# A change to a kernel

A Trainium2 kernel in raw Bass. Each change is traced through the code before it is run; then its result is given, and at the end why.

## The inputs

From the reference program:

~~~python
D_MODEL = 1024
BATCH = 1
SEQ = 512
DEPTH = 1
MLA_HEADS = 8
MLA_NOPE = 64
MLA_ROPE = 32
MLA_QK = MLA_NOPE + MLA_ROPE
MLA_V = 64
Q_LORA = 256
KV_LORA = 128
ROPE_THETA = 10000.0
Q_BLOCK = 128
RWKV_HEADS = 8
RWKV_HEAD = 64
RWKV_WIDTH = RWKV_HEADS * RWKV_HEAD
DECAY_LORA = 64
AAA_LORA = 64
GATE_LORA = 128
RWKV_SLAB = 3 * RWKV_WIDTH + DECAY_LORA + AAA_LORA + GATE_LORA
GN_EPS = 64e-5
IN_SIZES = (Q_LORA, KV_LORA, MLA_ROPE, RWKV_SLAB, D_MODEL, D_MODEL)
D_IN = sum(IN_SIZES)
N_EXPERTS = 32
TOP_K = 4
D_FF = D_MODEL
SWIGLU_LIMIT = 7.0
SWIGLU_ALPHA = 1.702
EXPERT_BLOCK = 128
NORM_EPS = 1e-6
kernel_name = 'hybrid_mla_rwkv7_moe_adaln'
~~~

The reference program's inputs, by name, type and shape:

~~~text
x: float32 [1, 512, 1024]
c: float32 [1, 1024]
positions: int32 [1, 512]
ada_w: float32 [1, 1024, 6144]
ada_b: float32 [1, 6144]
norm_mix_w: float32 [1, 1024]
norm_ffn_w: float32 [1, 1024]
w_in: float32 [1, 1024, 4256]
q_a_norm_w: float32 [1, 256]
w_q_up: float32 [1, 256, 768]
kv_a_norm_w: float32 [1, 128]
w_kv_up: float32 [1, 128, 1024]
q_norm_w: float32 [1, 96]
k_norm_w: float32 [1, 96]
w_o_mla: float32 [1, 512, 1024]
rwkv_mu: float32 [1, 1792]
rwkv_w0: float32 [1, 512]
rwkv_w2: float32 [1, 64, 512]
rwkv_a0: float32 [1, 512]
rwkv_a2: float32 [1, 64, 512]
rwkv_g2: float32 [1, 128, 512]
rwkv_k_k: float32 [1, 512]
rwkv_k_a: float32 [1, 512]
rwkv_r_k: float32 [1, 8, 64]
rwkv_ln_w: float32 [1, 512]
rwkv_ln_b: float32 [1, 512]
rwkv_w_o: float32 [1, 512, 1024]
w_out: float32 [1, 1024, 1024]
w_router: float32 [1, 1024, 32]
b_router: float32 [1, 32]
w_gate_up: float32 [1, 32, 1024, 2048]
b_gate_up: float32 [1, 32, 2048]
w_down: float32 [1, 32, 1024, 1024]
b_down: float32 [1, 32, 1024]
~~~

## The kernel

This version passes the check below. Parts that the changes do not touch are left out, as marked.

~~~python
import math
from contextlib import ExitStack
import concourse.bass as bass
from concourse import mybir
F32 = mybir.dt.float32
F32R = mybir.dt.float32r
BF16 = mybir.dt.bfloat16
I32 = mybir.dt.int32
U32 = mybir.dt.uint32
ALU = mybir.AluOpType
ACT = mybir.ActivationFunctionType
AX_X = mybir.AxisListType.X
P = 128
SEQ, D = 512, 1024
SBUF_END = 229344
NT, KD = SEQ // P, D // P
HEADS, NOPE, ROPE, DV = 8, 64, 32, 64
QK = NOPE + ROPE
# ... lines 19 to 21 left out
FT = WIDTH // P
# ... lines 23 to 28 left out
N_EXP, TOP_K, D_FF = 32, 4, 1024
# ... lines 30 to 37 left out
O_AHEAD = 3
# ... lines 39 to 46 left out
class Steps:
    def __init__(self, sem, names):
        self.sem, self.value, self.count = sem, {n: i + 1 for i, n in enumerate(names)}, 0
# ... lines 50 to 54 left out
    def at(self, name):
        return self.sem, self.value[name]
# ... lines 57 to 88 left out
    chunk, at = (OA, OB)[j // KD], slice(P * (j % KD), P * (j % KD) + P)
    return slot(g, chunk)[:, :, at], g.o_hi[:, j % O_AHEAD, :, :], low_slot(g, chunk)[:, :, at]
def branch_hi(g, sc, j):
    raw, hi, _ = branch_piece(g, j)
    return sc.copy(hi, raw)
def branch_lo(g, ve, j):
    raw, hi, lo = branch_piece(g, j)
# ... lines 96 to 110 left out
        mm = te.matmul(out[STRIP * c:STRIP * c + STRIP, :], g.cond[:, k, :], w[:, 512 * c:512 * c + 512], start=(k == 0), stop=(k == KD - 1))
# ... lines 112 to 114 left out
def phase_adaln(nc, g):
    a = g.a
    with ExitStack() as ctx:
# ... lines 118 to 125 left out
        vec = g.steps(ctx, "a_vec", ["rows", "zero", "cols", "cond", "rstd", "mod", "mcol", "gain", "w_hi"] + names("hh{}", KD) + ["w_lo"] + names("hl{}", KD))
        act = g.steps(ctx, "a_act", ["sig", "sq0", "sq1", "sq2", "sq3", "std"] + names("xn{}", NT) + names("h{}", KD))
        pe = g.steps(ctx, "a_pe", ["rows"] + names("k{}", 6) + names("t{}", HALF_K) + ["k6", "k7", "mcol"] + names("t{}", KD)[HALF_K:])
        ps = g.ps
# ... lines 130 to 132 left out
        def turned(k):
            return ps[FIRST + k % HALF_K][:, :]
# ... lines 135 to 158 left out
        def _(sc):
# ... lines 160 to 167 left out
            def small(dst, src):
                sc.dma_start(dst, src).then_inc(g.small_in, 16)
# ... lines 170 to 179 left out
            for t in range(NT):
                if t:
                    sc.wait_ge(*act.at(f"sq{t - 1}"))
                sc.activation(unused, g.x[:, t, :], ACT.Square, accum_out=g.ss[:, t:t + 1]).then_inc(*act(f"sq{t}"))
            sc.wait_ge(*act.at(f"sq{NT - 1}"))
            sc.wait_ge(g.eps_ready, 1)
            sc.activation(g.rstd[:, :], g.ss[:, :], ACT.Sqrt, bias=g.eps[:, 0:1], scale=1.0 / D).then_inc(*act("std"))
            sc.wait_ge(*vec.at("rstd"))
            for t in range(NT):
                sc.activation(xn[:, t, :], g.x[:, t, :], ACT.Copy, scale=g.rstd[:, t:t + 1]).then_inc(*act(f"xn{t}"))
            sc.wait_ge(*vec.at("gain"))
            for k in ks:
                sc.wait_ge(*pe.at(f"t{k}"))
                sc.activation(g.h32[:, k, :], turned(k), ACT.Identity, bias=g.mod1_cols[:, k:k + 1], scale=g.gain[:, k:k + 1]).then_inc(*act(f"h{k}"))
        @block.vector
        def _(ve):
# ... lines 196 to 205 left out
            ve.reciprocal(g.rstd[:, :], g.rstd[:, :]).then_inc(*vec("rstd"))
# ... lines 207 to 227 left out
        def _(te):
            def keep_busy(n):
                for _ in range(n):
                    te.matmul(ps[0][:, 0:P], g.ones[:, :], g.ones[:, :], start=True, stop=True)
# ... lines 232 to 241 left out
            te.transpose(ps[COLS][:, 0:N_ROWS], g.stage[:, :], g.ident[0:N_ROWS, 0:N_ROWS]).then_inc(*pe("rows"))
# ... lines 243 to 284 left out
        for at in (slice(0, 64), slice(64, P)):
# ... lines 286 to 317 left out
    for dst, n, cm in ((g.iota_row, P, 0), (g.iota_part, 1, 1)):
# ... lines 319 to 321 left out
def phase_project(nc, g):
    with ExitStack() as ctx:
# ... lines 324 to 337 left out
        outs = ["l0", "l1"] + [f"r{i}" for i in f4] + [f"k{i}" for i in f4] + ["ss"] + [f"{x}{i}" for i in f4 for x in ("zw", "za")]
# ... lines 339 to 341 left out
        pe_names = ["l0", "l1"]
# ... lines 343 to 356 left out
        vec = g.steps(ctx, "b_vec", ["not_mu", "w0", "w1", "w2", "l0", "l1"] + [x for i in f4 for x in (f"r{i}", f"w{i + 3}")] + ["late0"]
                      + [x for i in f4 for x in [f"k{i}", f"kk0{i}"] + ([f"w{i + 7}"])] + ["late1", "gain2"] + decay_names(0) + decay_names(1)
                      + ["nm", "rn", "w11", "v0"] + names("kk{}", 4) + forms(0) + ["wm"] + forms(1) + ["v1"] + decay_names(2) + forms(2) + ["v2", "v3"]
                      + decay_names(3) + forms(3) + names("bv{}", 4))
        block = ctx.enter_context(nc.Block())
        bank = {n: g.ps[j % BANKS] for j, n in enumerate(outs)}
# ... lines 363 to 389 left out
        def _(te):
# ... lines 391 to 400 left out
            def feature(name, chunk, i):
                n = tiles.index(name)
                te.wait_ge(*vec.at(f"w{n}"))
                hi, lo = g.w_hi[:, n % 3, :, :], low_slot(g, chunk)[:, :, P * i:P * i + P]
# ... lines 405 to 459 left out
        def _(sc):
            def own(name):
                dst, mu = token[name]
                sc.wait_ge(*pe.at(name))
                sc.activation(dst, bank[name][:, :], ACT.Copy, scale=g.not_mu[:, mu:mu + 1]).then_inc(*act(name))
# ... lines 465 to 494 left out
            for i in f4:
                sc.wait_ge(*pe.at(f"zw{i}"))
                sc.activation(sw[:, i, :], bank[f"zw{i}"][:, :], ACT.Sigmoid, bias=g.col("w0", i)).then_inc(*act(f"zw{i}"))
                sc.wait_ge(*pe.at(f"za{i}"))
                sc.activation(al[:, i, :], bank[f"za{i}"][:, :], ACT.Sigmoid, bias=g.col("a0", i)).then_inc(*act(f"za{i}"))
            split_hi(11)
            def exponentials(i):
                j = i % 2
                sc.wait_ge(*vec.at(f"L{i}"))
                sc.activation(ew[:, j, :], csum[:, j, :], ACT.Exp).then_inc(*act(f"ew{i}"))
                sc.wait_ge(*vec.at(f"Lp{i}"))
                sc.activation(sw[:, i, :], sw[:, i, :], ACT.Exp).then_inc(*act(f"ep{i}"))
                sc.activation(csum[:, j, :], csum[:, j, :], ACT.Exp, scale=-1.0).then_inc(*act(f"ei{i}"))
# ... lines 508 to 530 left out
        def _(ve):
# ... lines 532 to 537 left out
            def shift(name):
                dst, mu = token[name]
                ve.wait_ge(*act.at(name))
                ve.scalar_tensor_tensor(dst[:, 1:SEQ], bank[name][:, 0:SEQ - 1], g.col("mu", mu), dst[:, 1:SEQ], ALU.mult, ALU.add).then_inc(*vec(name))
# ... lines 542 to 574 left out
            def formed(i):
# ... lines 576 to 583 left out
                split = lambda x: x.rearrange("p (t n) -> p t n", t=NT)
                ve.wait_ge(*act.at(f"ew{i}"))
                ve.tensor_tensor(g.AR[:, i, :, 1, :], split(r), split(ew[:, j, :]), ALU.mult).then_inc(*vec(f"R{i}"))
                ve.wait_ge(*act.at(f"ep{i}"))
                ve.scalar_tensor_tensor(g.AR[:, i, :, 0, :], split(b), -1.0, split(sw[:, i, :]), ALU.mult, ALU.mult).then_inc(*vec(f"A{i}"))
# ... lines 589 to 600 left out
            ve.reciprocal(g.rn[:, :], g.rn[:, :]).then_inc(*vec("rn"))
# ... lines 602 to 620 left out
def phase_rwkv(nc, g):
    with ExitStack() as ctx:
# ... lines 623 to 634 left out
        X = [by_unit(g.v[:, f, :]) for f in fts]
# ... lines 636 to 653 left out
        turned = [["tab0", "tab1"], ["tab2", "tab3"], ["kc0", "kc1"], ["kc2", "kc3"], ["kd0", "kd1"], ["sv", "kr"], []]
# ... lines 655 to 684 left out
        vec = g.steps(ctx, "c_vec", vec_names)
        block = ctx.enter_context(nc.Block())
        ps = g.ps
# ... lines 688 to 709 left out
        def _(te):
# ... lines 711 to 728 left out
            for t in range(NT):
                for f in fts:
                    te.wait_ge(*(act.at(f"tm{f}{t - 2}") if t >= 2 else vec.at(f"gm{f}1{t}")))
                    cols = slice(P * t, P * t + P)
                    for i, src in enumerate((g.v[:, f, cols], g.Bt[:, f, cols], g.Kt[:, f, cols], g.AR[:, f, t, 0, :])):
                        mm = te.transpose(bank(f, t % 2)[:, P * i:P * i + P], src, g.ident[:, :])
# ... lines 735 to 771 left out
            for f in fts:
                te.wait_ge(*act.at(f"y1{f}1"))
                for t in range(NT):
                    for i in range(3):
                        for hh in pair:
                            u, cols = NT * hh + t, slice(64 * hh, 64 * hh + 64)
# ... lines 778 to 786 left out
            for f in fts:
                te.wait_ge(*vec.at(f"r{f}1"))
                te.wait_ge(*act.at(f"y0_{f}1"))
                for t in range(NT):
                    for i in range(3):
                        for hh in pair:
                            u, cols = NT * hh + t, slice(64 * hh, 64 * hh + 64)
# ... lines 794 to 803 left out
            for c in range(NCH):
                at = slice(64 * (c % 2), 64 * (c % 2) + 64)
# ... lines 806 to 828 left out
            for j in range(3):
                for t in range(NT):
                    mm = te.transpose(ps[j][:, P * t:P * t + P], g.mla_in[:, t, P * j:P * j + P], g.ident[:, :])
                mm.then_inc(*pe(f"ct{j}"))
            te.wait_ge(*vec.at("rs"))
            for r in range(NT):
                if r:
                    te.wait_ge(*pe.at(f"rs{r - 1}"))
                for t in range(NT):
                    f, at = (t + r) % FT, slice(STRIP * t, STRIP * t + HEADS)
                    mm = te.matmul(ps[4 + f][:, P * t:P * t + P], g.from_head[at, f, :], g.inv_dev[at, :], start=True, stop=True)
                mm.then_inc(*pe(f"rs{r}"))
        @block.gpsimd
        def _(po):
            def masked(l, f):
                mask = g.level_mask[:, l:l + 1, :].broadcast_to([P, UNITS, 64])
# ... lines 845 to 849 left out
            for f in fts:
                po.wait_ge(*pe.at(f"tm{f}3"))
                po.wait_ge(*pool.at(f"off{f}0"))
                eye = g.eye64[:, :].unsqueeze(1).broadcast_to([P, UNITS, 64])
# ... lines 854 to 862 left out
        def _(sc):
# ... lines 864 to 867 left out
            def whole(name, f, dst):
                sc.wait_ge(*pe.at(name))
                sc.copy(dst[:, f, :], bank(f, 0)[:, :]).then_inc(*act(name))
            for f in fts:
                whole(f"tr{f}", f, g.Kt)
            for l in LEVELS:
                for f in fts:
                    whole(f"xx{f}{l}", f, g.v)
                if l < 5:
                    t = l - 1
                    sc.activation(g.junk[:, t, 0:Q_LORA], g.mla_in[:, t, 0:Q_LORA], ACT.Square, accum_out=g.ss2[:, 0, t:t + 1]).then_inc(*act(f"sqq{t}"))
                    sc.activation(g.junk[:, t, Q_LORA:], g.mla_in[:, t, Q_LORA:Q_LORA + KV_LORA], ACT.Square, accum_out=g.ss2[:, 1, t:t + 1]).then_inc(*act(f"sqk{t}"))
                    sc.activation(g.bv[:, t, :], g.bv[:, t, :], ACT.Identity, bias=g.col("ln_b", t)).then_inc(*act(f"lb{t}"))
# ... lines 881 to 892 left out
            sc.activation(g.trig, g.turns, ACT.Sin).then_inc(*act("sin"))
            sc.wait_ge(*vec.at("vs1"))
            sc.activation(root_kv, inv2, ACT.Sqrt).then_inc(*act("rkv"))
            for f in fts:
                sc.wait_ge(*pool.at(f"bg{f}"))
                sc.activation(g.gate[:, f, :], g.gate[:, f, :], ACT.Copy, scale=g.col("ln_w", f)).then_inc(*act(f"gw{f}"))
# ... lines 899 to 904 left out
            sc.activation(g.inv_dev[:, :], ps[4][:, 0:P], ACT.Sqrt, bias=g.eps[:, 1:2], scale=1.0 / DV).then_inc(*act("std"))
            for j in range(3):
                sc.wait_ge(*pe.at(f"ct{j}"))
                w = g.col("q_a_norm_w", j) if j < 2 else g.col("kv_a_norm_w")
                sc.activation(g.cT[:, j, :], ps[j][:, :], ACT.Copy, scale=w).then_inc(*act(f"ct{j}"))
        @block.vector
        def _(ve):
            mask = g.gram_mask[:, :, :].rearrange("p a n -> p (a n)").unsqueeze(1).broadcast_to([P, 4, 128])
            for r in pair:
                for f in fts:
                    ve.wait_ge(*pe.at(f"gm{f}{r}"))
                    for hh in pair:
                        u = NT * hh + 2 * r
                        dst = gm_all[:, f, u:u + 2, :, :].rearrange("p u x n -> p (u x n)").rearrange("p (a n) -> p a n", a=4)
                        ve.tensor_tensor(dst, bank(f, hh)[:, :].rearrange("p (a n) -> p a n", a=4), mask, ALU.mult).then_inc(*vec(f"gm{f}{r}{hh}"))
            for l in LEVELS:
# ... lines 921 to 925 left out
                if l == 1:
# ... lines 927 to 930 left out
                    ve.tensor_scalar(g.turns[:, 0, :, :], g.ang, 1.0 / TWO_PI, 0.25, ALU.mult, ALU.add).then_inc(*vec("n0"))
                    ve.tensor_scalar(g.turns[:, 1, :, :], g.ang, 1.0 / TWO_PI, None, ALU.mult).then_inc(*vec("n1"))
                    ve.wait_ge(*vec.at("n1"))
                    ve.tensor_scalar(g.turns, g.turns, ROUND, None, ALU.add).then_inc(*vec("n2"))
                    ve.wait_ge(*vec.at("n2"))
                    ve.tensor_scalar(g.turns, g.turns, -ROUND, None, ALU.add).then_inc(*vec("n3"))
                elif l == 2:
                    ve.wait_ge(*vec.at("n3"))
                    for j in range(2):
                        rest = g.ang
                        for i, part in enumerate(TURN_PARTS):
                            dst = g.trig[:, j, :, :]
                            ve.scalar_tensor_tensor(dst, g.turns[:, j, :, :], -part, rest, ALU.mult, ALU.add).then_inc(*vec(f"r{j}_{i}"))
                            ve.wait_ge(*vec.at(f"r{j}_{i}"))
                            rest = dst
                elif l == 3:
                    ve.tensor_scalar(g.trig[:, 0, :, :], g.trig[:, 0, :, :], TWO_PI / 4, None, ALU.add).then_inc(*vec("shift"))
                    ve.wait_ge(*vec.at("shift"))
                    ve.tensor_scalar(g.turns, g.trig, PI_BELOW, None, ALU.min).then_inc(*vec("cl0"))
                    ve.wait_ge(*vec.at("cl0"))
                    ve.tensor_scalar(g.turns, g.turns, -PI_BELOW, None, ALU.max).then_inc(*vec("cl1"))
                    ve.tensor_tensor(g.kr[:, :, :], key, key, ALU.mult).then_inc(*vec("ksq"))
                    ve.wait_ge(*vec.at("ksq"))
                    ve.tensor_reduce(kr_ss, g.kr[:, :, :], AX_X, ALU.add).then_inc(*vec("kss"))
# ... lines 955 to 957 left out
                elif l == 4:
# ... lines 959 to 964 left out
                    ve.tensor_scalar(bias_k, kr_ss, 1.0 / QK, NORM_EPS, ALU.mult, ALU.add).then_inc(*vec("bk0"))
                    ve.wait_ge(*vec.at("bk0"))
                    ve.tensor_tensor(bias_k, bias_k, inv2, ALU.mult).then_inc(*vec("bk1"))
            for f in fts:
                ve.wait_ge(*pe.at(f"ry{f}"))
                for c in pair:
                    src = bank(f, c)[:, :].rearrange("p (t x n) -> p t x n", t=NT, x=2)[:, :, 0, :]
                    dst = g.AR[:, f, :, 1, 64 * c:64 * c + 64]
                    ve.tensor_tensor(dst, src, dst, ALU.add).then_inc(*vec(f"r{f}{c}"))
            for f in fts:
                ve.wait_ge(*pe.at(f"eg{f}"))
                for c in pair:
                    src = bank(f, c)[:, :].rearrange("p (t x n) -> p t x n", t=NT, x=2)
                    eye = g.eye64[:, :].unsqueeze(1).broadcast_to([P, NT, 64])
                    w = g.w_end[:, f, :].rearrange("p (t c) -> p t c", t=NT)[:, :, c:c + 1].broadcast_to([P, NT, 64])
# ... lines 980 to 983 left out
            for c in range(NCH - 1):
                for f in fts:
                    ve.wait_ge(*pe.at(f"s{c}_{f}"))
                    at = c + 1
                    dst = g.AR[:, f, at // 2, 0, 64 * (at % 2):64 * (at % 2) + 64]
                    ve.scalar_tensor_tensor(dst, bank(f, 0)[:, 0:64], g.w_end[:, f, c:c + 1], g.Kt[:, f, 64 * c:64 * c + 64],
# ... lines 990 to 1003 left out
                elif c == 5:
                    ve.wait_ge(*act.at("rkv"))
                    ve.reciprocal(scale_v, root_kv).then_inc(*vec("sv"))
# ... lines 1007 to 1012 left out
            for f in fts:
                ve.wait_ge(*pe.at(f"mean{f}"))
                ve.wait_ge(*vec.at(f"y{f}"))
                ve.scalar_tensor_tensor(yc_of(f), ps[f][:, :], -1.0 / DV, g.v[:, f, :], ALU.mult, ALU.add).then_inc(*vec(f"mean{f}"))
# ... lines 1017 to 1023 left out
            ve.reciprocal(g.inv_dev[:, :], g.inv_dev[:, :]).then_inc(*vec("rs"))
            gated(2)
            gated(3)
            ve.wait_ge(*pe.at(f"rs{NT - 1}"))
            ve.wait_ge(*vec.at("yg3"))
def phase_mla(nc, g):
    with ExitStack() as ctx:
        (g.sqk, g.rope, g.ssn, g.stat, g.wcol) = g.sb(
            ctx, sqk=([P, 2 * HEADS, QK], F32), rope=([P, 2, 4, HEADS, HALF], F32),
             ssn=([P, NT, 2 * HEADS], F32), stat=([P, 4, NT * HEADS], F32), wcol=([P, 2], F32))
        g.o_tok, g.probT, g.v_tok = g.Kt, g.bv[:, 0:2, :], g.gate
        g.qk = g.AR[:, :, :, :, :].rearrange("p f t x n -> p (f t x n)")[:, 0:4 * HEADS * QK].rearrange("p (a h n) -> p a h n", a=2, h=2 * HEADS)
        qkT = [buf[0:QK, :, :].rearrange("p a (b n) -> p (a b) n", n=SEQ) for buf in (g.x, g.mod)]
        inv2, kr_ss, bias_q, bias_k, root_kv, scale_v = (g.small[:, i, :] for i in range(6))
# ... lines 1038 to 1062 stand in the diff
        pe = g.steps(ctx, "d_pe", pe_names)
        block = ctx.enter_context(nc.Block())
        ps = g.ps
        last = len(units) - 1
        @block.sync
        def _(sp):
            for i, n in enumerate(("q_norm_w", "k_norm_w")):
                sp.dma_start(g.wcol[0:NOPE, i:i + 1], g.a[n][:, 0:NOPE].rearrange("a n -> n a"), allow_slow_non_contiguous=True).then_inc(cols_in, 16)
# ... lines 1071 to 1075 left out
        def _(te):
            def up(t):
                at = slice(P * t, P * t + P)
                for i in range(2):
                    if t:
                        te.wait_ge(*vec.at(f"k{i}_{t - 1}"))
                    te.matmul(ps[2 + i][:, :], g.cT[:, 2, at], g.w_kv[:, 512 * i:512 * i + 512], start=True, stop=True).then_inc(*pe(f"kv{i}_{t}"))
                for i in range(2):
                    if t:
                        te.wait_ge(*act.at(f"q{i}_{t - 1}"))
                    for k in range(2):
                        mm = te.matmul(ps[i][:, 0:384], g.cT[:, k, at], g.w_q[:, k, 384 * i:384 * i + 384], start=(k == 0), stop=(k == 1))
                    mm.then_inc(*pe(f"q{i}_{t}"))
# ... lines 1089 to 1094 stand in the diff
            keep_busy(ps[7], 16)
            for t in ts:
# ... lines 1097 to 1145 stand in the diff
            values(last)
            te.wait_ge(*vec.at(f"ov{last}"))
            for j in range(4):
                for t in ts:
                    mm = te.transpose(ps[j][:, P * t:P * t + P], g.o_tok[:, t, P * j:P * j + P], g.ident[:, :])
                mm.then_inc(*pe(f"ot{j}"))
        @block.gpsimd
        def _(po):
            for f in range(FT):
                po.wait_ge(*vec.at(f"yn{f}"))
                po.tensor_tensor(g.yT[:, f, :], g.Kt[:, f, :], g.bv[:, f, :], ALU.add).then_inc(*pool(f"ya{f}"))
# ... lines 1157 to 1166 stand in the diff
            for t in ts:
                x = g.qk[:, t % 2, :, :]
                for i in range(2):
                    kv = ps[2 + i][:, :].rearrange("p (h n) -> p h n", h=4)
                    sc.wait_ge(*pe.at(f"kv{i}_{t}"))
                    if t:
                        sc.wait_ge(*vec.at(f"red{t - 1}"))
                    sc.activation(g.sqk[:, 8 + 4 * i:12 + 4 * i, 0:NOPE], kv[:, :, 0:NOPE], ACT.Square).then_inc(*act(f"kq{i}_{t}"))
                for i in range(2):
                    kv = ps[2 + i][:, :].rearrange("p (h n) -> p h n", h=4)
                    sc.activation(g.v_tok[:, t, 256 * i:256 * i + 256].rearrange("p (h n) -> p h n", h=4), kv[:, :, NOPE:], ACT.Copy, scale=scale_v[:, t:t + 1]).then_inc(*act(f"vv{i}_{t}"))
                if t >= 2:
                    sc.wait_ge(*pe.at(f"tq{t - 2}3"))
# ... lines 1180 to 1183 left out
                    sc.wait_ge(*act.at(f"q{i}_{t}"))
                if t:
                    sc.wait_ge(*vec.at(f"rq{t - 1}"))
                sc.activation(g.sqk[:, 0:HEADS, :], x[:, 0:HEADS, :], ACT.Square).then_inc(*act(f"sq{t}"))
                sc.wait_ge(*vec.at(f"red{t}"))
                sc.activation(g.ssn[:, t, HEADS:2 * HEADS], g.ssn[:, t, HEADS:2 * HEADS], ACT.Sqrt, bias=bias_k[:, t:t + 1], scale=1.0 / QK).then_inc(*act(f"sk{t}"))
                if t:
                    query_root(t - 1)
# ... lines 1192 to 1201 stand in the diff
                if u == 0:
# ... lines 1203 to 1216 stand in the diff
            probs_copy(last)
            for j in range(4):
                sc.wait_ge(*pe.at(f"ot{j}"))
                sc.copy(g.oT_hi[:, j, :], ps[j][:, :]).then_inc(*act(f"ot{j}"))
        @block.vector
        def _(ve):
            ve.memset(g.wcol[NOPE:QK, :], 1.0).then_inc(*vec("ones"))
            for f in range(FT):
                ve.tensor_tensor(g.Kt[:, f, :], ps[4 + f][:, :], g.Kt[:, f, :], ALU.mult).then_inc(*vec(f"yn{f}"))
            def turned(t):
                for j in range(2):
                    ve.wait_ge(*pe.at(f"tq{t}{j}"))
                    dst = qkT[0][:, 4 * j:4 * j + 4, P * t:P * t + P]
                    ve.tensor_scalar(dst, ps[4 + j][0:QK, :].rearrange("p (h n) -> p h n", h=4), g.wcol[0:QK, 0:1], None, ALU.mult).then_inc(*vec(f"tq{t}{j}"))
            def query_scale(t):
                at = slice(HEADS * t, HEADS * t + HEADS)
                ve.wait_ge(*act.at(f"sn{t}"))
                ve.reciprocal(g.ssn[:, t, 0:HEADS], g.ssn[:, t, 0:HEADS]).then_inc(*vec(f"fr{t}"))
                ve.wait_ge(*vec.at(f"fr{t}"))
                ve.tensor_scalar(fq[:, at], g.ssn[:, t, 0:HEADS], SCALE, None, ALU.mult).then_inc(*vec(f"fs{t}"))
            for t in ts:
                x = g.qk[:, t % 2, :, :]
                ve.wait_ge(*act.at(f"kq1_{t}"))
                ve.tensor_reduce(g.ssn[:, t, HEADS:2 * HEADS], g.sqk[:, 8:16, 0:NOPE], AX_X, ALU.add).then_inc(*vec(f"red{t}"))
                ve.wait_ge(*act.at(f"q1_{t}"))
                x1, x2 = x[:, 0:HEADS, NOPE:NOPE + HALF], x[:, 0:HEADS, NOPE + HALF:QK]
                tmp = [g.rope[:, t % 2, i, :, :] for i in range(4)]
                for i, (n, xx) in enumerate((("c1_", x1), ("s2_", x2), ("c2_", x2), ("s1_", x1))):
                    ve.tensor_tensor(tmp[i], xx, g.tab[:, i, t:t + 1, :].broadcast_to([P, HEADS, HALF]), ALU.mult).then_inc(*vec(f"{n}{t}"))
                ve.wait_ge(*act.at(f"sq{t}"))
                ve.wait_ge(*vec.at(f"s1_{t}"))
                ve.tensor_tensor(x1, tmp[0], tmp[1], ALU.subtract).then_inc(*vec(f"o1_{t}"))
                ve.tensor_tensor(x2, tmp[2], tmp[3], ALU.add).then_inc(*vec(f"o2_{t}"))
                ve.wait_ge(*act.at(f"sk{t}"))
                fk = g.ssn[:, t, HEADS:2 * HEADS]
                ve.reciprocal(fk, fk).then_inc(*vec(f"rk{t}"))
                ve.wait_ge(*vec.at(f"rk{t}"))
                for i in range(2):
# ... lines 1255 to 1285 stand in the diff
                    i = AHEAD_AT.index(u - 1)
                    ve.wait_ge(*act.at(f"wh{i}"))
                    branch_lo(g, ve, i).then_inc(*vec(f"wl{i}"))
            inverse(last)
            output(last - 2)
            output(last - 1)
            output(last)
def phase_output(nc, g):
    with ExitStack() as ctx:
# ... lines 1295 to 1299 left out
        ks, ts = range(KD), range(NT)
        rows_in, cols_in, gain_done = (g.sem(ctx, n) for n in ("rows_back", "mod_cols_in", "gain_done"))
        tiles = [f"{x}{i}" for x in ("oa", "ob", "ga", "gb") for i in ks] + [f"w{t}{n}" for n in range(4) for t in ts]
        pieces = [(GA + i // 2, i % 2) for i in range(4)] + [(GB + i // 2, i % 2) for i in range(4)] + [(WOUT + i // 2, i % 2) for i in range(4)]
        through = [f"g{x}{2 * i + 1}" for x in "ab" for i in range(4)] + [f"w3{n}" for n in range(4)]
        pe = g.steps(ctx, "e_pe", tiles)
        js, fs = range(2 * KD), range(FT)
        act = g.steps(ctx, "e_act", names("yh{}", FT) + [x for i in ks for x in [f"oa{i}", f"wh{i + O_AHEAD}"] + ([f"p{i // 4}"] if i % 4 == 3 else [])]
                      + [f"wh{j}" for j in js[KD + O_AHEAD:]]
                      + [x for i in range(4) for x in (f"ga{2 * i}", f"ga{2 * i + 1}", f"p{i + 2}")]
                      + [x for i in range(3) for x in (f"gb{2 * i}", f"gb{2 * i + 1}", f"p{i + 6}")]
                      + ["gb6", "m0", "gb7"] + names("m{}", 8)[1:] + ["p9", "p10"] + [f"sq{t}0" for t in ts] + ["p11"] + [f"sq{t}{n}" for n in (1, 2, 3) for t in ts])
        both = [x for i in ks[:-1] for x in ((f"gb{i}", f"m{i}") + ((f"p{6 + i // 2}",) if i % 2 else ()))] + ["s0", "gb7", "m7"]
        evens = [x for n in range(4) for t in ts for x in ([f"w{t}{n}", f"x_w{t}{n}"] + (["p11"] if (t, n) == (0, 2) else []))]
        vec = g.steps(ctx, "e_vec", names("ol{}", FT) + [f"wl{O_AHEAD}"] + names("yl{}", FT) + [x for j in js[O_AHEAD + 1:KD + O_AHEAD] for x in [f"wl{j}"] + ([f"p{j // 4 - 1}"] if j in (6, 10) else [])]
                      + [x for i in ks for x in [f"ob{i}"] + ([f"wl{KD + O_AHEAD + i}"] if O_AHEAD + i < KD else [])]
                      + [x for i in range(4) for x in (f"ga{2 * i}", f"ga{2 * i + 1}", f"p{i + 2}")] + both + names("s{}", 8)[1:] + ["p9", "p10"] + evens)
        block = ctx.enter_context(nc.Block())
        bank = {n: g.ps[(j + 4) % 8] for j, n in enumerate(tiles)}
# ... lines 1319 to 1334 left out
        def _(te):
            def freed(name):
                j = tiles.index(name)
                te.wait_ge(*reader[tiles[j - 8]].at(tiles[j - 8]))
            def product(name, pairs, cols=SEQ):
                j = tiles.index(name)
                if j >= 8:
                    te.wait_ge(*reader[tiles[j - 8]].at(tiles[j - 8]))
                for n, (lhsT, rhs) in enumerate(pairs):
                    mm = te.matmul(bank[name][:, 0:cols], lhsT, rhs, start=(n == 0), stop=(n == len(pairs) - 1))
                mm.then_inc(*pe(name))
            for j in js:
                name, (hi, lo) = tiles[j], ((g.oT_hi, g.oT_lo), (g.yT_hi, g.yT_lo))[j // KD]
                if j >= 8:
                    te.wait_ge(*reader[tiles[j - 8]].at(tiles[j - 8]))
                if j >= O_AHEAD:
                    te.wait_ge(*vec.at(f"wl{j}"))
# ... lines 1352 to 1354 left out
                for f in fs:
                    te.matmul(bank[name][:, :], w_hi[:, f, :], hi[:, f, :], start=(f == 0), stop=False)
                    te.matmul(bank[name][:, :], w_lo[:, f, :], hi[:, f, :], start=False, stop=False)
                for f in fs:
                    if j % KD == 0:
                        te.wait_ge(*vec.at(f"ol{f}" if j == 0 else f"yl{f}"))
                    mm = te.matmul(bank[name][:, :], w_hi[:, f, :], lo[:, f, :], start=False, stop=(f == FT - 1))
                mm.then_inc(*pe(name))
            te.wait_ge(lo_rounded, 4)
            for x in "ab":
                for i in ks:
                    n = 4 * (x == "b") + i // 2
                    te.wait_ge(*vec.at(f"p{n}"))
                    at = slice(P * (i % 2), P * (i % 2) + P)
# ... lines 1369 to 1372 left out
            for t in ts:
                freed(f"w{t}0")
            for k in ks:
                w_hi, w_lo = g.g_hi[:, 0, k, :], g.g_lo[:, 0, k, :]
                te.wait_ge(*act.at(f"m{k}"))
                for t in ts:
                    at = slice(P * t, P * t + P)
# ... lines 1380 to 1382 left out
                for t in ts:
                    at = slice(P * t, P * t + P)
# ... lines 1385 to 1387 left out
            for n in range(1, 4):
                te.wait_ge(*vec.at(f"p{8 + n}"))
                w_hi, w_lo = g.g_hi[:, n % 2, :, :], g.g_lo[:, n % 2, :, :]
                for t in ts:
                    at = slice(P * t, P * t + P)
# ... lines 1393 to 1398 left out
        def _(po):
# ... lines 1400 to 1404 left out
            po.tensor_tensor(g.w_gain[:, :, :], g.w_router[:, :, :], g.mod_cols[:, 1, :].unsqueeze(2).broadcast_to([P, KD, N_EXP]), ALU.mult).then_inc(gain_done, 1)
        @block.scalar
        def _(sc):
# ... lines 1408 to 1427 left out
            def weight_hi(j):
                sc.wait_ge(*chunk_loaded(g, (OA, OB)[j // KD]))
                sc.wait_ge(*pe.at(tiles[j - O_AHEAD]))
                branch_hi(g, sc, j).then_inc(*act(f"wh{j}"))
            for f in fs:
                sc.copy(g.yT_hi[:, f, :], g.yT[:, f, :]).then_inc(*act(f"yh{f}"))
            for i in ks:
                branch(i)
                weight_hi(i + O_AHEAD)
                if i % 4 == 3:
                    split_hi(i // 4)
            for j in js[KD + O_AHEAD:]:
# ... lines 1440 to 1453 left out
            def squares(n):
                at = slice(256 * n, 256 * n + 256)
                for t in ts:
# ... lines 1457 to 1459 left out
                    sc.activation(g.gated[:, 1, 0:256], g.x[:, t, at], ACT.Square, accum_out=g.squares[:, t, n:n + 1]).then_inc(*act(f"sq{t}{n}"))
# ... lines 1461 to 1467 left out
        def _(ve):
# ... lines 1469 to 1474 left out
            def gate(x, dst, i):
                ve.wait_ge(*act.at(f"{x}{i}"))
                ve.wait_ge(*(vec.at(f"ob{i}") if x == "gb" else act.at(f"oa{i}")))
                ve.tensor_tensor(dst[:, i, :], g.gated[:, i % 2, :], dst[:, i, :], ALU.mult).then_inc(*vec(f"{x}{i}"))
# ... lines 1479 to 1481 left out
            def weight_lo(j):
                ve.wait_ge(*act.at(f"wh{j}"))
                branch_lo(g, ve, j).then_inc(*vec(f"wl{j}"))
            for f in fs:
                ve.tensor_tensor(g.oT_lo[:, f, :], g.ps[f][:, :], g.oT_hi[:, f, :].bitcast(F32), ALU.subtract).then_inc(*vec(f"ol{f}"))
            weight_lo(O_AHEAD)
            for f in fs:
                ve.wait_ge(*act.at(f"yh{f}"))
                ve.tensor_tensor(g.yT_lo[:, f, :], g.yT[:, f, :], g.yT_hi[:, f, :].bitcast(F32), ALU.subtract).then_inc(*vec(f"yl{f}"))
            for j in js[O_AHEAD + 1:KD + O_AHEAD]:
# ... lines 1492 to 1494 left out
            for i in ks:
                branch(i)
                if KD + O_AHEAD + i < len(js):
                    weight_lo(KD + O_AHEAD + i)
# ... lines 1499 to 1515 left out
            for n in range(4):
                for t in ts:
                    name, at = f"w{t}{n}", slice(256 * n, 256 * n + 256)
# ... lines 1519 to 1526 left out
class Turns:
    def __init__(self, sem, order):
        self.sem, self.place, self.n, self.done = sem, {s: i + 1 for i, s in enumerate(order)}, len(order), 0
# ... lines 1530 to 1536 left out
    def at(self, name, turn):
        return self.sem, self.n * turn + (self.n + self.place[name])
# ... lines 1539 to 1558 left out
def phase_route(nc, g):
    with ExitStack() as ctx:
# ... lines 1561 to 1570 left out
        wide_bias = g.bias[0:N_EXP, :, :].rearrange("p s n -> p (s n)")
        narrow_bias = g.bias[N_EXP:2 * N_EXP, 0, :]
# ... lines 1573 to 1585 left out
        ex = rows[:, 2788:2804].rearrange("p (t k) -> p t k", t=NT)
# ... lines 1587 to 1589 left out
        ts, ks = range(NT), range(KD)
        pe = g.steps(ctx, "f_pe", names("h{}", KD) + ["c", "cb", "lgT", "lg", "count", "rank", "js", "base", "tok", "prob_of", "table", "total"])
        act = g.steps(ctx, "f_act", ["std"] + [f"h{k}" for k in ks[1::2]] + ["ones_b", "later_b"] + names("xr{}", NT) + ["bias_up"] + names("ex{}", NT))
        vec = g.steps(ctx, "f_vec", ["ss"] + [f"h{k}" for k in ks[0::2]] + ["rstd", "merge", "c", "lgT", "lg0", "lg"]
                      + names("max{}", NT) + names("mi{}", NT) + ["idx", "neg", "choice", "mask", "mask2", "later4",
                         "b0", "b1", "b2", "b3", "b4", "part", "whole", "spread", "base", "rank", "placed", "place", "place_i", "slot_i", "job_i", "slot_f", "job_f"]
                      + [f"{x}{h}" for h in range(2) for x in ("in_slot", "in_job", "in_tok")]
                      + ["inv", "prob", "prob_hi", "prob_lo", "in_hi", "js", "jg", "goal", "tok", "in_lo", "je", "lt", "table", "tab", "nb", "prob0", "prob_of"])
# ... lines 1598 to 1601 left out
        ps = g.ps
# ... lines 1603 to 1622 left out
        def _(po):
# ... lines 1624 to 1630 left out
            po.tensor_tensor(chosen, choice, wide(g.prob[:, :, :]), ALU.mult).then_inc(*pool("chosen"))
# ... lines 1632 to 1637 left out
        def _(sc):
            sc.wait_ge(*vec.at("ss"))
            sc.activation(rstd, ss, ACT.Sqrt, bias=g.eps[:, 0:1], scale=1.0 / D).then_inc(*act("std"))
# ... lines 1641 to 1646 left out
            for t in ts:
                sc.activation(h2[:, t, :], g.x[:, t, :], ACT.Copy, scale=rstd[:, t:t + 1]).then_inc(*act(f"xr{t}"))
# ... lines 1649 to 1654 left out
            for t in ts:
                sc.activation(ex[:, t, :], top[:, t, 0:TOP_K], ACT.Exp, bias=neg[:, t:t + 1], accum_out=total[:, t:t + 1]).then_inc(*act(f"ex{t}"))
# ... lines 1657 to 1659 left out
        def _(te):
# ... lines 1661 to 1670 left out
            def keep_busy(n):
                for _ in range(n):
                    te.matmul(ps[6][:, 256:384], g.ones[:, :], g.ones[:, :], start=True, stop=True)
            for k in ks:
                features(k)
            te.wait_ge(*vec.at("h0"))
# ... lines 1677 to 1729 left out
        def _(ve):
# ... lines 1731 to 1733 left out
            ve.tensor_reduce(ss, g.squares[:, :, :], AX_X, ALU.add).then_inc(*vec("ss"))
# ... lines 1735 to 1738 left out
            ve.reciprocal(rstd, rstd).then_inc(*vec("rstd"))
            ve.tensor_reduce(merge, g.ident[:, :].rearrange("p (c e) -> p e c", c=4), AX_X, ALU.add).then_inc(*vec("merge"))
# ... lines 1741 to 1761 left out
            ve.tensor_copy(mask[:, :, :, :], mask_one.unsqueeze(2).broadcast_to([P, NT, 4, N_EXP])).then_inc(*vec("mask2"))
            ve.tensor_copy(g.fourfold[:, :].rearrange("p (a e) -> p a e", a=4), g.later[0:N_EXP, 0:N_EXP].unsqueeze(1).broadcast_to([N_EXP, 4, N_EXP])).then_inc(*vec("later4"))
# ... lines 1764 to 1783 left out
            units = NT * TOP_K
            goal = g.goal[:, :, :].rearrange("p t k -> p (t k)")
            for h in range(2):
# ... lines 1787 to 1791 left out
                ve.tensor_tensor(g.in_job[:, at, :], in_job[:, at, :], goal[:, at].unsqueeze(2).broadcast_to([P, n, JOBS]), ALU.mult).then_inc(*vec(f"in_tok{h}"))
            ve.wait_ge(*act.at("ex3"))
            then(ve.reciprocal(inv, total), "inv")
            then(ve.tensor_tensor(g.prob[:, :, :], ex, inv.unsqueeze(2).broadcast_to([P, NT, TOP_K]), ALU.mult), "prob")
# ... lines 1796 to 1820 left out
def phase_experts(nc, g):
    with ExitStack() as ctx:
        (g.xT, g.bias_part, g.aT, g.row, g.tick, g.last_quarter, g.biased) = g.sb(ctx, xT=([P, KD, CAP], F32), bias_part=([P, 2, 512], F32), aT=([P, KD, CAP], F32), row=([P, 1], I32), tick=([P, 3], F32),
             last_quarter=([P, 512], F32), biased=([P, G, 512], F32))
        ts = range(NT)
        act_out, gated_c, up_c = (g.mod[:, i, 0:256 * G].rearrange("p (b n) -> p b n", b=G) for i in range(3))
        ps = g.ps
# ... lines 1828 to 1830 left out
        vec = Turns(g.sem(ctx, "m_vec"), ["aT", "ad0", "ad1", "ad2", "uc0", "ac0", "uc1", "ac1", "uc2", "ac2", "row", "xl", "share", "goal", "yw", "y"])
# ... lines 1832 to 1863 left out
        def turned(b, r):
            return turn_bank[b // 2][:, 256 * (b % 2) + P * r:256 * (b % 2) + P * r + P]
# ... lines 1866 to 2176 left out
        g.ps = [ctx.enter_context(nc.psum_tensor(f"bank{i}", [P, 512], F32)) for i in range(8)]
# ... lines 2178 to 2267 left out
~~~

## The check

Each version is built for the chip and then run in the instruction-level simulator with its race detector on. The run must end, and the outputs must be finite and agree with the reference within bounds. A version can fail by a data race, a semaphore race, a deadlock, NaN or inf, wrong values, a read of memory that it has not written, or a refusal by the build. The simulator fills memory that was never written with NaN and refuses most reads of bytes that still belong to an earlier tile. The race detector takes semaphore waits and drains, with what follows from them, as order. Queue order serves between TensorE's matmuls and transposes, except in the row-tile case below; on another engine it does not order a compute instruction's write after an earlier compute instruction's read, whatever the distance. It also counts as data races, when nothing orders them, two engines on one PSUM bank and 32-partition quadrant, reads included; two matmuls from different row tiles of one tiling mode into one bank and quadrant; and two Pool instructions in which different Q7 cores both read or both write the same 16 partitions, the cores being counted from each operand's start partition. A wait on an engine's compute instruction covers its earlier compute instructions. Most reads of SBUF or PSUM bytes last written under another tensor's name are refused, padding included.

## Change 1, to the kernel above

~~~diff
--- before.py
+++ after.py
@@ -1038,25 +1038,32 @@
         fq = g.stat[:, 3, :]
         prob = g.qk[:, 0, :, :].rearrange("p h n -> p (h n)").rearrange("p (a n) -> p a n", n=SEQ)
         cols_in = g.sem(ctx, "norm_cols_in")
-        ts, units = range(NT), range(NT * HEADS)
+        groups = [(t, h, n) for t, n in enumerate((4, 2, 1, 1)) for h in range(0, HEADS, n)]
+        ts, units = range(NT), range(len(groups))
         SCALE = float(QK) ** -0.5
-        AHEAD_AT = [25 + i for i in range(O_AHEAD)]
+        AHEAD_AT = [15 + i for i in range(O_AHEAD)]
+        def columns(u):
+            t, h, n = groups[u]
+            return slice(HEADS * t + h, HEADS * t + h + n)
         maxs, negs, sums = (g.stat[:, i, :] for i in range(3))
         rsums = g.sqk[:, 0, 0:NT * HEADS]
+        turns = lambda t: [f"tq{t}2", f"tq{t}3"] if t < NT - 2 else [f"tq{t}{j}" for j in range(4)]
         act = g.steps(ctx, "d_act", [n for t in ts for n in [f"{x}{t}" for x in ("kq0_", "kq1_", "vv0_", "vv1_", "q0_", "q1_", "sq", "sk")]
-                         + ([f"sn{t - 1}", f"tq{t - 1}2", f"tq{t - 1}3"] if t else [])] + ["tq32", "tq33", "sn3"] + [x for u in units for x in [f"ex{u}"] + ([f"pc{u - 1}"] if u else []) + ([f"wh{AHEAD_AT.index(u)}"] if u in AHEAD_AT else [])]
+                         + ([f"sn{t - 1}"] + turns(t - 1) if t else [])] + ["sn3"]
+                      + [x for u in units for x in [f"ex{u}"] + (["tq32", "tq33"] if u == 0 else [f"pc{u - 1}"]) + ([f"wh{AHEAD_AT.index(u)}"] if u in AHEAD_AT else [])]
                       + [f"pc{len(units) - 1}"] + names("ot{}", 4))
         vec = g.steps(ctx, "d_vec", ["ones"] + names("yn{}", FT)
                       + [x for t in ts for x in [f"{n}{t}" for n in ("red", "c1_", "s2_", "c2_", "s1_", "o1_", "o2_", "rk", "k0_", "k1_", "kr_")]
-                         + ([f"tq{t - 1}0", f"tq{t - 1}1", f"fr{t - 1}", f"fs{t - 1}"] if t else []) + [f"rq{t}"]] + ["tq30", "tq31", "fr3", "fs3"]
-                      + [x for u in units for x in ([f"ov{u - 3}"] if u >= 3 else []) + [f"mx{u}", f"ng{u}"] + ([f"rs{u - 1}"] if u else []) + ([f"wl{AHEAD_AT.index(u - 1)}"] if u - 1 in AHEAD_AT else [])] + [f"rs{len(units) - 1}", f"ov{len(units) - 3}", f"ov{len(units) - 2}", f"ov{len(units) - 1}"])
+                         + ([f"tq{t - 1}0", f"tq{t - 1}1", f"fr{t - 1}", f"fs{t - 1}"] if 0 < t < NT - 1 else []) + [f"rq{t}"]]
+                      + ["mx0", "ng0", "mx1", "ng1", "tq30", "tq31", "fr2", "fs2", "fr3", "fs3"]
+                      + [x for u in units for x in ([f"ov{u - 3}"] if u >= 3 else []) + ([f"mx{u}", f"ng{u}"] if u >= 2 else []) + ([f"rs{u - 1}"] if u else [])
+                         + ([f"wl{AHEAD_AT.index(u - 1)}"] if u - 1 in AHEAD_AT else [])] + [f"rs{len(units) - 1}", f"ov{len(units) - 3}", f"ov{len(units) - 2}", f"ov{len(units) - 1}"])
         pool = g.steps(ctx, "d_pool", names("ya{}", FT))
         outs = [f"{x}{t}" for t in ts for x in ("kv0_", "kv1_", "q0_", "q1_")]
         tqs = [f"tq{t}{j}" for t in ts for j in range(4)]
         pe_names = outs[0:4]
         for t in ts:
-            pe_names += outs[4 * (t + 1):4 * (t + 2)] + tqs[4 * t:4 * t + 4]
-        pe_names += ["s0", "s1"]
+            pe_names += outs[4 * (t + 1):4 * (t + 2)] + (["s0", "s1"] if t == NT - 1 else []) + tqs[4 * t:4 * t + 4]
         for u in units:
             pe_names += ([f"s{u + 2}"] if u + 2 < len(units) else []) + [f"pt{u}"] + ([f"o{u - 1}"] if u else [])
         pe_names += [f"o{len(units) - 1}"] + names("ot{}", 4)
@@ -1089,6 +1096,43 @@
             def keep_busy(bank, n):
                 for _ in range(n):
                     te.matmul(bank[:, 0:P], g.ones[:, :], g.ones[:, :], start=True, stop=True)
+            def turned_by(t, j):
+                return (vec if j < 2 and t != NT - 2 else act).at(f"tq{t}{j}")
+            def scores(u):
+                qt, h0, heads = groups[u]
+                if h0 == 0:
+                    te.wait_ge(*turned_by(qt, 1))
+                    te.wait_ge(*turned_by(qt, 3))
+                if u >= 3:
+                    te.wait_ge(*act.at(f"ex{u - 3}"))
+                else:
+                    te.wait_ge(*(act.at(f"q{u}_{NT - 1}") if u < 2 else vec.at(f"k0_{NT - 1}")))
+                bank, n = ps[u % 3], P * (qt + 1)
+                for i in range(heads):
+                    lo, hi = n * i, n * i + n
+                    te.matmul(bank[:, lo:hi], qkT[0][:, h0 + i, P * qt:n], qkT[1][:, h0 + i, 0:n], start=True, stop=False)
+                    mm = te.matmul(bank[:, hi - P:hi], g.ident_b[:, :], g.causal_b[:, :], start=False, stop=True)
+                mm.then_inc(*pe(f"s{u}"))
+            def turn(u):
+                qt, _, heads = groups[u]
+                te.wait_ge(*act.at(f"ex{u}"))
+                if u >= 2:
+                    te.wait_ge(*act.at(f"pc{u - 2}"))
+                else:
+                    te.wait_ge(*(turned_by(NT - 1, 0) if u else vec.at(f"k1_{NT - 1}")))
+                for b in range(heads * (qt + 1)):
+                    mm = te.transpose(ps[3 + u % 2][:, P * b:P * b + P], prob[:, u % 3, P * b:P * b + P], g.ident[:, :])
+                mm.then_inc(*pe(f"pt{u}"))
+            def values(u):
+                qt, h0, heads = groups[u]
+                te.wait_ge(*act.at(f"pc{u}"))
+                te.wait_ge(*(vec.at(f"ov{u - 2}") if u >= 2 else turned_by(NT - 1, 1 + u)))
+                for i in range(heads):
+                    for kt in range(qt + 1):
+                        b = (qt + 1) * i + kt
+                        mm = te.matmul(ps[5 + u % 2][:, DV * i:DV * i + DV], g.probT[:, u % 2, P * b:P * b + P], g.v_tok[:, kt, DV * (h0 + i):DV * (h0 + i) + DV],
+                                       start=(kt == 0), stop=(kt == qt))
+                mm.then_inc(*pe(f"o{u}"))
             te.wait_ge(g.up_in, 32)
             up(0)
             te.wait_ge(*vec.at(f"yn{FT - 1}"))
@@ -1097,49 +1141,20 @@
                 if t + 1 < NT:
                     up(t + 1)
                 else:
-                    te.wait_ge(*act.at(f"q0_{t}"))
-                    keep_busy(ps[0], 18)
+                    scores(0)
+                    scores(1)
+                    keep_busy(ps[2], 4)
                 for j in range(4):
                     te.wait_ge(*vec.at(f"o2_{t}" if j < 2 else f"kr_{t}"))
                     if t:
-                        te.wait_ge(*(vec if j < 2 else act).at(f"tq{t - 1}{j}"))
+                        te.wait_ge(*turned_by(t - 1, j))
                     for h in range(4):
                         mm = te.transpose(ps[4 + j][0:QK, P * h:P * h + P], g.qk[:, t % 2, 4 * j + h, :], g.ident[:, :])
                     mm.then_inc(*pe(f"tq{t}{j}"))
-            def scores(u):
-                qt, h = u // HEADS, u % HEADS
-                if u >= 3:
-                    te.wait_ge(*act.at(f"ex{u - 3}"))
-                bank, n = ps[u % 3], P * (qt + 1)
-                te.matmul(bank[:, 0:n], qkT[0][:, h, P * qt:n], qkT[1][:, h, 0:n], start=True, stop=False)
-                te.matmul(bank[:, n - P:n], g.ident_b[:, :], g.causal_b[:, :], start=False, stop=True).then_inc(*pe(f"s{u}"))
-            def turn(u):
-                qt = u // HEADS
-                te.wait_ge(*act.at(f"ex{u}"))
-                if u >= 2:
-                    te.wait_ge(*act.at(f"pc{u - 2}"))
-                for kt in range(qt + 1):
-                    mm = te.transpose(ps[3 + u % 2][:, P * kt:P * kt + P], prob[:, u % 3, P * kt:P * kt + P], g.ident[:, :])
-                mm.then_inc(*pe(f"pt{u}"))
-            def values(u):
-                qt, h = u // HEADS, u % HEADS
-                te.wait_ge(*act.at(f"pc{u}"))
-                if u >= 2:
-                    te.wait_ge(*vec.at(f"ov{u - 2}"))
-                for kt in range(qt + 1):
-                    mm = te.matmul(ps[5 + u % 2][:, 0:DV], g.probT[:, u % 2, P * kt:P * kt + P], g.v_tok[:, kt, DV * h:DV * h + DV],
-                                   start=(kt == 0), stop=(kt == qt))
-                mm.then_inc(*pe(f"o{u}"))
-            keep_busy(ps[0], 6)
-            te.wait_ge(*vec.at("tq31"))
-            te.wait_ge(*act.at("tq33"))
-            scores(0)
-            scores(1)
+            keep_busy(ps[2], 20)
             for u in units:
                 if u + 2 <= last:
                     scores(u + 2)
-                if u == 0:
-                    keep_busy(ps[7], 14)
                 turn(u)
                 if u:
                     values(u - 1)
@@ -1157,10 +1172,10 @@
         @block.scalar
         def _(sc):
             def turned(t):
-                for j in (2, 3):
+                for j in (range(4) if t == NT - 2 else (2, 3)):
                     sc.wait_ge(*pe.at(f"tq{t}{j}"))
-                    dst = qkT[1][:, 4 * (j % 2):4 * (j % 2) + 4, P * t:P * t + P]
-                    sc.activation(dst, ps[4 + j][0:QK, :].rearrange("p (h n) -> p h n", h=4), ACT.Copy, scale=g.wcol[0:QK, 1:2]).then_inc(*act(f"tq{t}{j}"))
+                    dst = qkT[j // 2][:, 4 * (j % 2):4 * (j % 2) + 4, P * t:P * t + P]
+                    sc.activation(dst, ps[4 + j][0:QK, :].rearrange("p (h n) -> p h n", h=4), ACT.Copy, scale=g.wcol[0:QK, j // 2:j // 2 + 1]).then_inc(*act(f"tq{t}{j}"))
             def query_root(t):
                 sc.wait_ge(*vec.at(f"rq{t}"))
                 sc.activation(g.ssn[:, t, 0:HEADS], g.ssn[:, t, 0:HEADS], ACT.Sqrt, bias=bias_q[:, t:t + 1], scale=1.0 / QK).then_inc(*act(f"sn{t}"))
@@ -1192,10 +1207,9 @@
                     if t == 1:
                         sc.wait_ge(cols_in, 32)
                     turned(t - 1)
-            turned(NT - 1)
             query_root(NT - 1)
             def probs_copy(u):
-                n = P * (u // HEADS + 1)
+                n = P * groups[u][2] * (groups[u][0] + 1)
                 sc.wait_ge(*pe.at(f"pt{u}"))
                 if u >= 2:
                     sc.wait_ge(*pe.at(f"o{u - 2}"))
@@ -1203,14 +1217,20 @@
                     sc.wait_ge(*pool.at(f"ya{FT - 1}"))
                 sc.copy(g.probT[:, u % 2, 0:n], ps[3 + u % 2][:, 0:n]).then_inc(*act(f"pc{u}"))
             for u in units:
-                n = P * (u // HEADS + 1)
-                if u % HEADS == 0:
-                    sc.wait_ge(*vec.at(f"fs{u // HEADS}"))
+                qt, h0, heads = groups[u]
+                n = P * (qt + 1)
+                if h0 == 0:
+                    sc.wait_ge(*vec.at(f"fs{qt}"))
                 sc.wait_ge(*vec.at(f"ng{u}"))
-                sc.activation(prob[:, u % 3, 0:n], ps[u % 3][:, 0:n], ACT.Exp, bias=negs[:, u:u + 1], scale=fq[:, u:u + 1],
-                              accum_out=sums[:, u:u + 1]).then_inc(*act(f"ex{u}"))
+                for i in range(heads):
+                    c = HEADS * qt + h0 + i
+                    mm = sc.activation(prob[:, u % 3, n * i:n * i + n], ps[u % 3][:, n * i:n * i + n], ACT.Exp, bias=negs[:, c:c + 1], scale=fq[:, c:c + 1],
+                                       accum_out=sums[:, c:c + 1])
+                mm.then_inc(*act(f"ex{u}"))
                 if u:
                     probs_copy(u - 1)
+                else:
+                    turned(NT - 1)
                 if u in AHEAD_AT:
                     sc.wait_ge(*chunk_loaded(g, OA))
                     branch_hi(g, sc, AHEAD_AT.index(u)).then_inc(*act(f"wh{AHEAD_AT.index(u)}"))
@@ -1255,31 +1275,41 @@
                     kv = ps[2 + i][:, :].rearrange("p (h n) -> p h n", h=4)
                     ve.tensor_tensor(x[:, 8 + 4 * i:12 + 4 * i, 0:NOPE], kv[:, :, 0:NOPE], fk[:, 4 * i:4 * i + 4].unsqueeze(2).broadcast_to([P, 4, NOPE]), ALU.mult).then_inc(*vec(f"k{i}_{t}"))
                 ve.tensor_tensor(x[:, 8:16, NOPE:QK], g.kr[:, t:t + 1, :].broadcast_to([P, HEADS, ROPE]), fk.unsqueeze(2).broadcast_to([P, HEADS, ROPE]), ALU.mult).then_inc(*vec(f"kr_{t}"))
-                if t:
+                if 0 < t < NT - 1:
                     if t == 1:
                         ve.wait_ge(cols_in, 32)
                     turned(t - 1)
                     query_scale(t - 1)
                 ve.tensor_reduce(g.ssn[:, t, 0:HEADS], g.sqk[:, 0:HEADS, :], AX_X, ALU.add).then_inc(*vec(f"rq{t}"))
+            def highest(u):
+                qt, _, heads = groups[u]
+                at = columns(u)
+                ve.wait_ge(*pe.at(f"s{u}"))
+                ve.tensor_reduce(maxs[:, at], ps[u % 3][:, 0:P * heads * (qt + 1)].rearrange("p (h n) -> p h n", h=heads), AX_X, ALU.max).then_inc(*vec(f"mx{u}"))
+                ve.wait_ge(*vec.at(f"mx{u}"))
+                ve.scalar_tensor_tensor(negs[:, at], maxs[:, at], -1.0, fq[:, at], ALU.mult, ALU.mult).then_inc(*vec(f"ng{u}"))
+            for u in range(2):
+                highest(u)
             turned(NT - 1)
+            query_scale(NT - 2)
             query_scale(NT - 1)
             def output(u):
-                qt, h = u // HEADS, u % HEADS
+                qt, h0, heads = groups[u]
                 ve.wait_ge(*pe.at(f"o{u}"))
                 ve.wait_ge(*vec.at(f"rs{u}"))
                 if u == 0:
                     ve.wait_ge(*pool.at(f"ya{FT - 1}"))
-                ve.tensor_scalar(g.o_tok[:, qt, DV * h:DV * h + DV], ps[5 + u % 2][:, 0:DV], rsums[:, u:u + 1], None, ALU.mult).then_inc(*vec(f"ov{u}"))
+                split = lambda x: x.rearrange("p (h n) -> p h n", h=heads)
+                ve.tensor_tensor(split(g.o_tok[:, qt, DV * h0:DV * (h0 + heads)]), split(ps[5 + u % 2][:, 0:DV * heads]),
+                                 rsums[:, columns(u)].unsqueeze(2).broadcast_to([P, heads, DV]), ALU.mult).then_inc(*vec(f"ov{u}"))
             def inverse(u):
                 ve.wait_ge(*act.at(f"ex{u}"))
-                ve.reciprocal(rsums[:, u:u + 1], sums[:, u:u + 1]).then_inc(*vec(f"rs{u}"))
+                ve.reciprocal(rsums[:, columns(u)], sums[:, columns(u)]).then_inc(*vec(f"rs{u}"))
             for u in units:
                 if u >= 3:
                     output(u - 3)
-                ve.wait_ge(*pe.at(f"s{u}"))
-                ve.tensor_reduce(maxs[:, u:u + 1], ps[u % 3][:, 0:P * (u // HEADS + 1)], AX_X, ALU.max).then_inc(*vec(f"mx{u}"))
-                ve.wait_ge(*vec.at(f"mx{u}"))
-                ve.tensor_scalar(negs[:, u:u + 1], maxs[:, u:u + 1], fq[:, u:u + 1], -1.0, ALU.mult, ALU.mult).then_inc(*vec(f"ng{u}"))
+                if u >= 2:
+                    highest(u)
                 if u:
                     inverse(u - 1)
                 if u - 1 in AHEAD_AT:
~~~

### Trace

1. The diff, hunk by hunk.
   - Unit table: `groups` holds (t, first head, head count) with counts 4, 2, 1, 1, giving 2+4+8+8 = 22 units. `AHEAD_AT` becomes 15, 16, 17, and `columns(u)` and `turns(t)` are new.
   - Step lists for `d_act`, `d_vec` and `d_pe` are reordered: `s0`, `s1` move before the `tq3*` names, and the vector engine's `tq2*` names go to the scalar list.
   - TensorE helpers `scores`, `turn`, `values` move up and loop over heads; `turned_by` is new. Banks are `ps[u % 3]`, `ps[3 + u % 2]`, `ps[5 + u % 2]`.
   - TensorE body: at t = 3, `scores(0)`, `scores(1)` and `keep_busy(ps[2], 4)` replace a wait on `q0_3` and `keep_busy(ps[0], 18)`. After the loop stands `keep_busy(ps[2], 20)`.
   - Scalar `turned(t)` does four tiles for t = 2; `turned(3)` moves behind `ex0`; Exp runs once per head.
   - Vector: `highest`, `output`, `inverse` work on column ranges; `turned(2)` is gone, and two `highest` calls precede `turned(3)`.

2. Do the step lists match issue order? Scalar at t = 3 ends `sk3`, `sn2`, then `turned(2)` with j = 0..3; `turns(2)` lists all four. Next come `sn3`, `ex0`, `tq32`, `tq33`, `ex1`, `pc0`, which is the list. Vector at t = 3 emits `kr_3`, `rq3`, `mx0`, `ng0`, `mx1`, `ng1`, `tq30`, `tq31`, `fr2`, `fs2`, `fr3`, `fs3`, again the list. For u = 2 the list gives `mx2`, `ng2`, `rs1`; at u = 3, `ov0`, `mx3`, `ng3`, `rs2`. The code agrees. TensorE gives `s0`, `s1`, `tq30`..`tq33`, then `s2`, `pt0`, `s3`, `pt1`, `o0`. Orders agree.

3. Do the packed scores spoil accumulation in one bank? For u = 0, n = 128 and head i uses columns 128i to 128i+128; each head's start matmul is followed at once by its causal addition. The Trainium skill's PSUM page says `first_mm` clears the bank's written bits but not its data. The earlier head's group has ended by then, so its sums survive. For u = 2, n = 256 and the two heads fill 512 columns. The matmuls are legal and stay inside one bank.

4. Are `ps[0]` and `ps[1]` free for the early scores? `scores(0)` waits on `act.at("q0_3")` and `scores(1)` on `q1_3`, the scalar steps that free the query banks. Their operands for t = 0 are covered by `turned_by(0, 1)` (vector `tq01`) and `turned_by(0, 3)` (scalar `tq03`). This closes.

5. Is `ps[2]` free for `keep_busy(ps[2], 4)`? The helper is `te.matmul(bank[:, 0:P], g.ones[:, :], g.ones[:, :], start=True, stop=True)`, so it writes columns 0 to 127 of all 128 partitions of `ps[2]`.
   - What lies there: `up(3)`, issued in trip t = 2, wrote `kv0_3` with `te.matmul(ps[2 + i][:, :], ...)` at i = 0.
   - Who reads it: scalar `kq0_3` and `vv0_3`, and vector `k0_3`, which multiplies `kv[:, :, 0:NOPE]` of `ps[2]` by `fk`.

6. Which waits precede that matmul on TensorE? After `up(3)` come the t = 2 transposes, waiting for `o2_2`, `kr_2` and the t = 1 evacuations. Trip t = 3 takes the else branch: `tq01`, `tq03`, `q0_3`, then `q1_3`. The scalar waits cover `kq0_3` and `vv0_3`, which stand earlier in `d_act`. No vector value reached is past `kr_2`, while `k0_3` comes after it in `d_vec`.

7. Could some chain make `k0_3` finish before `q1_3`? The reverse holds. Vector waits on `act.at("q1_3")` before the rope products, and on `act.at("sk3")` before `rk3`, which precedes `k0_3`. `sk3` follows `sq3`, which follows the query copies. So `q1_3` leads to `sk3`, `rk3`, `k0_3`, and TensorE, released at `q1_3`, is held only by the eight short score matmuls. Nothing orders the four ones matmuls against the read by `k0_3`. The new `scores(2)` does carry a wait on `vec.at("k0_3")` for this same bank, but it issues only in the later unit loop.

8. Consequence of step 7: heads 0 and 1 of `kv0_3` share columns 0 to 127, so the key read can get 128.0 instead. Both engines also touch one bank and all four quadrants without order; the skill's PSUM page treats a TensorE write beside a VectorE read there as a collision.

9. Is the second `keep_busy(ps[2], 20)` similar? It follows the t = 3 transposes, which wait for `kr_3`, later than `k0_3` and `k1_3` in `d_vec`. That one is ordered.

10. Remaining banks. `turn(0)` takes `ps[3]` after `k1_3`; `turn(1)` takes `ps[4]` after `tq30`; `values(0)` takes `ps[5]` after vector `tq31`; `values(1)` takes `ps[6]` after scalar `tq32`. The t = 3 transposes into `ps[4]` and `ps[5]` wait on scalar `tq20`, `tq21`, now the right engine. These close.

11. Does `ex0` write `prob`, an alias of `g.qk[:, 0]`, too early? Scalar waited for `tq20`..`tq23`, the last readers of the t = 2 half. The t = 3 transposes read the other half. Closed. `ng0` reads `fq` columns 0 to 3 after a wait on `mx0`, which covers `fs0`.

12. Is there a waiting cycle? `ng0` needs `s0`, issued before the t = 3 transposes; `ex0` needs `ng0`; `turned(3)` on scalar needs `tq32`, whose own waits are `kr_3` and `tq22`, both earlier. No cycle appears. New operands are legal: vector `output` takes one PSUM input, and `highest` reduces along the free axis within a bank.

13. Forecast: the firm fault is the four filler matmuls into `ps[2]` ahead of `k0_3`, missing an ordering on every schedule. Wrong values could follow from the same overwrite, but the race detector would meet the unordered pair first. A data race is expected.

Verdict before the run: it fails with a data race (chance of passing: 4 in 100).

### Result

The version failed with a data race.

~~~text
PsumBankConflict: PSUM bank conflict (core 0): PE WRITE(bank2) and the earlier DVE READ(bank2) both use PSUM bank 2, partitions 0-31, and nothing orders them: the earlier instruction is DVE instruction #334 and engine PE is only synchronized with DVE instructions through #322.
Prior Instruction I-5016 : DVE TensorTensor wait:S[d_vec]>=57 out=[dt.float32@sb_AR_set+2304:[[4096, 128], [96, 4], [1, 64]]] in=[dt.float32@bank2_set:[[512, 128], [128, 4], [1, 64]], dt.float32@sb_ssn_set+56:[[64, 128], [1, 4], [0, 64]]] op=AluOpType.mult  update:S[d_vec]++1
Current Instruction I-4288 :  PE Matmult out=[dt.float32@bank2_set:[[512, 128], [1, 128]]] in=[dt.float32@sb_ones_set:[[128, 128], [1, 128]], dt.float32@sb_ones_set:[[128, 128], [1, 128]]] start_tensor_calc=True stop_tensor_calc=True tile_size=(128, 128) tile_position=(0, 0) 
~~~

## Trying a fix

Steps 5 to 8 found this fault. The PE write is the `keep_busy(ps[2], 4)` matmul into bank2; the DVE read, instruction #334, is `k0_3`, while PE is synchronized only through #322. A wait on `k0_3` keeps bank and filler where the change put them.

~~~diff
--- before.py
+++ after.py
@@ -1144,4 +1144,5 @@
                     scores(0)
                     scores(1)
+                    te.wait_ge(*vec.at(f"k0_{t}"))
                     keep_busy(ps[2], 4)
                 for j in range(4):
~~~

The wait orders the filler after the vector read of `ps[2]`; `q1_3` already covers the scalar reads. No step count changes. No cycle arises: `k0_3` needs `sk3` and `up(3)`, and neither depends on the t = 3 transposes, while `s0` and `s1` are issued before the wait. The second filler follows `kr_3`. What remains is a fault hidden by the first one, perhaps in the earlier `AHEAD_AT` units, whose chunk loading rests on left-out lines. Chance of passing: 88 in 100.

The patched version passed the check.

The pass confirms that the wait on `k0_3` orders the first filler after the last read of `ps[2]` and brings no deadlock; the patched version was not run on a chip. The patch cures the fault. It gives up an overlap: the t = 3 transposes for j = 0 and 1, which themselves wait for vector `o2_3` and scalar `tq20` and `tq21`, now also wait for `k0_3`. Issuing the filler after the `kr_3` wait would be another place, untried.

## Why change 1 failed

The rule comes from the stated check: two engines on one PSUM bank and quadrant need an order, reads included. TensorE's farthest direct vector wait before the filler was `tq11`, value 46 of `d_vec`, and `k0_3` is value 58. The earlier kernel's filler at this place used `ps[0]` after `q0_3`, the last read there.

A chip would be exposed as well. The Trainium skill's PSUM page reports an error and wrong data when the two accesses overlap, and a filler that lands first destroys keys still to be read (not run).

The trace in hindsight. The forecast of a data race was right, and steps 5 and 7 decided it.

Step 6, "No vector value reached is past `kr_2`", is false: the t = 2 transposes wait for `tq10` and `tq11`, values 45 and 46, past `kr_2` at 44. Both still precede `k0_3` at 58.

Step 8, "heads 0 and 1 of `kv0_3` share columns 0 to 127", is false: 512 columns over four heads give 128 each, so those columns hold head 0 only. Its 128.0 assumes the contents of `g.ones`, whose fill is left out.

Step 2's scalar order rests partly on left-out lines. The patched version keeps the rest of the change, so its pass bears out the conclusions of steps 3, 4 and 9 to 12 for this check, with one wait more ahead of the t = 3 transposes.

To carry over. When filler matmuls are moved to another PSUM bank, list every engine that still reads that bank, and check that the waits already passed on TensorE reach the last reader, not just the reader on one engine.
